# A change to a kernel

A Trainium2 kernel in Tile for eight cores. Each change is traced through the code before it is run; then its result is given, and at the end why.

## The inputs

From the reference program:

~~~python
D_MODEL = 1024
BATCH = 1
SEQ = 512
DEPTH = 2
EPS = 1e-6
D_FF = 2816
RET_HEADS = 4
RET_DK = 128
RET_DV = 256
RET_QK = RET_HEADS * RET_DK
RET_V = RET_HEADS * RET_DV
RET_CHUNK = 128
ROPE_BASE = 10000.0
DIL_CONFIGS = ((128, 1), (512, 4), (2048, 16))
DIL_HEADS_PER_GROUP = 4
DIL_HEADS = DIL_HEADS_PER_GROUP * len(DIL_CONFIGS)
DIL_DH = 128
DIL_WIDTH = DIL_HEADS * DIL_DH
DIL_OUT = DIL_HEADS_PER_GROUP * DIL_DH
N_BUCKETS = 32
MAX_DISTANCE = 1024
NEG = -1e30
IN_SIZES = (RET_QK, RET_QK, RET_V, RET_V, DIL_WIDTH, DIL_WIDTH, DIL_WIDTH, D_MODEL, D_MODEL)
IN_WIDTH = sum(IN_SIZES)
IN_SPLITS = tuple(int(s) for s in np.cumsum(IN_SIZES)[:-1])
kernel_name = "hybrid_retention_dilated_macaron_encoder"
_drawn_inputs = setup_float32
def setup_float32(seed: int = 0) -> dict:
    key = jax.random.key(0)
    ks = jax.random.split(key, 24)
    f32 = jnp.float32
    nrm = lambda k, shape, fan_in: jax.random.normal(k, shape, f32) * (fan_in ** -0.5)
    gain = lambda k, shape: 1.0 + 0.02 * jax.random.normal(k, shape, f32)
    decay_exp = (5.0 + jnp.arange(RET_HEADS, dtype=f32))[None, None, :] + \
        0.25 * jax.random.uniform(ks[9], (DEPTH, 2, RET_HEADS), f32)
    return {
        "x": jax.random.normal(ks[0], (BATCH, SEQ, D_MODEL), f32),
        "rel_bias": 0.2 * jax.random.normal(ks[1], (N_BUCKETS, DIL_HEADS), f32),
        "norm_ffn1": gain(ks[2], (DEPTH, D_MODEL)),
        "ffn1_gate": nrm(ks[3], (DEPTH, D_MODEL, D_FF), D_MODEL),
        "ffn1_up": nrm(ks[4], (DEPTH, D_MODEL, D_FF), D_MODEL),
        "ffn1_down": nrm(ks[5], (DEPTH, D_FF, D_MODEL), D_FF),
        "norm_mix": gain(ks[6], (DEPTH, D_MODEL)),
        "w_in": nrm(ks[7], (DEPTH, D_MODEL, IN_WIDTH), D_MODEL),
        "b_gate": 0.02 * jax.random.normal(ks[8], (DEPTH, 2 * D_MODEL), f32),
        "ret_decay_exp": decay_exp,
        "ret_norm": gain(ks[10], (DEPTH, RET_V)),
        "w_ret_o": nrm(ks[11], (DEPTH, RET_V, D_MODEL), RET_V),
        "dil_q_norm": gain(ks[12], (DEPTH, DIL_DH)),
        "dil_k_norm": gain(ks[13], (DEPTH, DIL_DH)),
        "w_dil_o": nrm(ks[14], (DEPTH, DIL_OUT, D_MODEL), DIL_OUT),
        "w_out": nrm(ks[15], (DEPTH, D_MODEL, D_MODEL), D_MODEL),
        "norm_ffn2": gain(ks[16], (DEPTH, D_MODEL)),
        "ffn2_gate": nrm(ks[17], (DEPTH, D_MODEL, D_FF), D_MODEL),
        "ffn2_up": nrm(ks[18], (DEPTH, D_MODEL, D_FF), D_MODEL),
        "ffn2_down": nrm(ks[19], (DEPTH, D_FF, D_MODEL), D_FF),
    }
def setup_float32(seed=0):
    import zlib
    import numpy as np
    out = dict(_drawn_inputs(seed))
    spreads = {}
    factors = {'rel_bias': 3.463,
     'norm_ffn1': 3.932,
     'norm_mix': 2.862,
     'b_gate': 8.0,
     'ret_norm': 6.281,
     'dil_q_norm': 8.0,
     'dil_k_norm': 8.0,
     'norm_ffn2': 5.128}
    for name, (base, spread) in spreads.items():
        noise = np.random.default_rng([zlib.crc32(name.encode()), seed]).standard_normal(out[name].shape)
        drawn = base * np.exp(spread * noise) if base else spread * noise
        out[name] = __import__('jax').numpy.asarray(drawn.astype(out[name].dtype))
    for name, factor in factors.items():
        out[name] = (out[name] * factor).astype(out[name].dtype)
    return out
def setup_inputs():
    return {k: jnp.asarray(v).astype(jnp.bfloat16) for k, v in setup_float32(0).items()}
~~~

## The kernel

This version passes the check below.

~~~python
import math
import numpy as np
import ml_dtypes
import concourse.bass as bass
from concourse import mybir
BF = mybir.dt.bfloat16
HF = mybir.dt.float16
F32 = mybir.dt.float32
AF = mybir.ActivationFunctionType
OP = mybir.AluOpType
AX = mybir.AxisListType
PSUM = bass.MemoryType.PSUM
DRAM = bass.MemoryType.DRAM
GROUPS = [list(range(8))]
EPS = 1e-6
L = 2
FT = [(0, 128), (128, 128), (256, 96)]
CV0, CRV, CV12, CK0, CRK, CK1, CQ, CRQ, CRG, CGA, CGB = 0, 128, 384, 640, 768, 896, 1152, 1536, 1664, 1920, 2048
WMC = 2176
def input_shard_spec():
    ax = ("core_a", "core_b", "hbm")
    return {
        "ffn1_gate": (None, None, ax),
        "ffn1_up": (None, None, ax),
        "ffn1_down": (None, None, ax),
        "ffn2_gate": (None, None, ax),
        "ffn2_up": (None, None, ax),
        "ffn2_down": (None, None, ax),
        "w_ret_o": (None, None, ax),
        "w_dil_o": (None, None, ax),
        "w_out": (None, None, ax),
    }
def _t5_bucket(rel):
    nb, max_exact = 16, 8
    ret = np.where(rel > 0, nb, 0)
    n = np.abs(rel)
    nf = np.maximum(n, 1).astype(np.float32)
    large = max_exact + (np.log(nf / np.float32(max_exact)) / np.float32(math.log(1024 / max_exact)) * np.float32(nb - max_exact)).astype(np.int32)
    large = np.minimum(large, nb - 1)
    return ret + np.where(n < max_exact, n, large)
def _consts():
    bf = ml_dtypes.bfloat16
    n = np.arange(512)
    t = (n // 128) + 4 * (n % 128)
    hot = np.zeros((2, 35, 7 * 255), np.float32)
    m = np.arange(-127, 128)
    for j in range(2):
        for ph in range(7):
            s = (ph - 2 - j) if ph < 6 else 0
            d = s + 4 * m
            col = ph * 255 + np.arange(255)
            hot[j, _t5_bucket(d), col] = 1.0
            hot[j, 32, col] = np.where(np.abs(d) <= 64, 0.0, -1e30)
            hot[j, 33, col] = np.where((d % 4 == 0) & (np.abs(d) <= 256), 0.0, -1e30)
            hot[j, 34, col] = np.where(d % 16 == 0, 0.0, -1e30)
    inv = (10000.0 ** (-np.arange(64, dtype=np.float32) / 64)).astype(np.float32)
    ang = t[None, :].astype(np.float32) * inv[:, None]
    cs = np.stack([np.concatenate([np.cos(ang)] * 2, 0), np.concatenate([np.sin(ang)] * 2, 0)], 1).astype(np.float32)
    rot = np.zeros((128, 128), np.float32)
    for i in range(64):
        rot[i + 64, i] = -1.0
        rot[i, i + 64] = 1.0
    delta = np.zeros((2, 128, 4, 256), np.float32)
    for j in range(2):
        tq = np.concatenate([t[128 * j:128 * j + 128], t[256 + 128 * j:384 + 128 * j]])
        for kb in range(4):
            tk = t[128 * kb:128 * kb + 128]
            delta[j, :, kb, :] = tq[None, :] - tk[:, None]
    eye = np.eye(128, dtype=np.float32)
    return dict(hot=hot.astype(bf), cs=cs, rot=rot.astype(np.float16), delta=delta.reshape(2, 128, 1024), eye32=eye, eyeh=eye.astype(np.float16), eye=eye.astype(bf), flip=eye[::-1].astype(bf))
def kernel(tc, ins, outs):
    nc = tc.nc
    V, S, T, G, SP = nc.vector, nc.scalar, nc.tensor, nc.gpsimd, nc.sync
    E = mybir.EngineType
    S.preload_act_table_set("natural_log_exp_and_others")
    C = {k: nc.inline_tensor(v, name="c_" + k) for k, v in _consts().items()}
    spid = SP.snap(SP.partition_id())
    sh = nc.s_assert_within(SP.snap(spid >> 1), 0, 3, skip_runtime_bounds_check_because="rank is below 8")
    gpid = G.snap(G.partition_id())
    gh = nc.s_assert_within(G.snap(gpid >> 1), 0, 3, skip_runtime_bounds_check_because="rank is below 8")
    gj = G.snap(gpid & 1, min_val=0, max_val=1)
    vj = V.snap(V.partition_id() & 1, min_val=0, max_val=1)
    from contextlib import ExitStack
    with ExitStack() as es:
        def pool(name, bufs=1, space=None):
            kw = {} if space is None else {"space": space}
            return es.enter_context(tc.tile_pool(name=name, bufs=bufs, **kw))
        cp = pool("const")
        wp = pool("w")
        ap1 = pool("act1")
        ap2 = pool("act2", 2)
        ap3 = pool("act3", 3)
        dr = pool("dram", 1, DRAM)
        pm = pool("pm", 4, PSUM)
        pS = pool("pS", 1, PSUM)
        pt = pool("pt", 1, PSUM)
        def mm(name, shape=(128, 512)):
            return pm.tile(list(shape), F32, name=name, tag="mm")
        es.enter_context(tc.manual_schedule(engines={E.PE, E.Activation, E.DVE, E.SP}))
        xt = []
        xr = ins["x"][0].rearrange("(i r) d -> r i d", r=4)
        for r in range(4):
            a = ap1.tile([128, 1024], BF, name=f"xt{r}", tag=["rt1", "rt2", "PT", "K0V"][r])
            SP.dma_start(out=a[:], in_=xr[r])
            xt.append(a)
        g1a = cp.tile([128, 8], BF, name="g1a")
        S.dma_start(out=g1a[:], in_=ins["norm_ffn1"][0].rearrange("(k p) -> p k", p=128))
        eyeh = cp.tile([128, 128], HF, name="eyeh")
        S.dma_start(out=eyeh[:], in_=C["eyeh"][:, :])
        rbl = cp.tile([35, 3], BF, name="rbl")
        G.dma_start(out=rbl[:], in_=C["eye"][93:128, 125:128])
        hot = ap1.tile([35, 1785], BF, name="hot", tag="XO")
        G.dma_start(out=hot[:], in_=C["hot"][bass.ds(gj, 1), :, :].squeeze(0))
        G.dma_start(out=rbl[0:32, :], in_=ins["rel_bias"].rearrange("b (g h) -> b g h", h=4)[:, :, bass.ds(gh, 1)].squeeze(2))
        de = cp.tile([128, 4], BF, name="de")
        for l in range(L):
            for d in range(2):
                G.dma_start(out=de[:, 2 * l + d:2 * l + d + 1], in_=ins["ret_decay_exp"][l, d, bass.ds(gh, 1)].partition_broadcast(128))
        eye = cp.tile([128, 128], BF, name="eye")
        G.dma_start(out=eye[:], in_=C["eye"][:, :])
        flip = cp.tile([128, 128], BF, name="flip")
        G.dma_start(out=flip[:], in_=C["flip"][:, :])
        eye32 = cp.tile([128, 128], F32, name="eye32")
        G.dma_start(out=eye32[:], in_=C["eye32"][:, :])
        xc = ap1.tile([128, 4, 128], BF, name="xc", tag="Q")
        for r in range(4):
            G.dma_start(out=xc[:, r, :], in_=xr[r][:, bass.ds(gpid * 128, 128)])
        gn = cp.tile([128, 32], F32, name="gn")
        gnb = cp.tile([128, 32], BF, name="gnb")
        GC = {}
        V.memset(gnb[:], 0.0)
        def ld(key, src, n):
            c = ld.c
            for l in range(L):
                GC[key, l] = c + l * (n // L)
            G.dma_start(out=gnb[:, c:c + n], in_=src)
            ld.c += n
        ld.c = 0
        for nm in ("norm_mix", "norm_ffn2", "norm_ffn1"):
            ld(nm, ins[nm][:, bass.ds(gpid * 128, 128)].rearrange("l p -> p l"), 2)
        for nm in ("dil_q_norm", "dil_k_norm"):
            ld(nm, ins[nm].rearrange("l p -> p l"), 2)
        for l in range(L):
            GC["ret", l] = ld.c
            G.dma_start(out=gnb[:, ld.c:ld.c + 2], in_=ins["ret_norm"].rearrange("l (h d p) -> l h p d", h=4, d=2)[l, bass.ds(gh, 1)].squeeze(0))
            ld.c += 2
        for l in range(L):
            GC["b", l] = ld.c
            G.dma_start(out=gnb[:, ld.c:ld.c + 2], in_=ins["b_gate"].rearrange("l (d c p) -> l c p d", d=2, c=8)[l, bass.ds(gpid, 1)].squeeze(0))
            ld.c += 2
        dl = ap1.tile([128, 1024], F32, name="dl", tag="OAD")
        G.dma_start(out=dl[:], in_=C["delta"][bass.ds(gj, 1), :, :].squeeze(0))
        roth = cp.tile([128, 128], HF, name="rot")
        G.dma_start(out=roth[:], in_=C["rot"][:, :])
        cs = cp.tile([128, 2, 512], F32, name="cs")
        G.dma_start(out=cs[:], in_=C["cs"][:, :, :])
        cso = cp.tile([128, 2, 256], F32, name="cso")
        for qb in range(2):
            G.dma_start(out=cso[:, :, 128 * qb:128 * qb + 128], in_=C["cs"][:, :, bass.ds(gj * 128 + 256 * qb, 128)])
        def gcol(nm, l, d=0):
            c = GC[nm, l] + d
            return gn[:, c:c + 1]
        def load_ffn(l, w):
            wg = wp.tile([128, 8, 352], BF, name=f"wg{w}_{l}", tag=f"wg{w}")
            wu = wp.tile([128, 8, 352], BF, name=f"wu{w}_{l}", tag=f"wu{w}")
            wd = wp.tile([128, 8, 3, 128], BF, name=f"wd{w}_{l}", tag=f"wd{w}")
            gs = ins[f"ffn{w}_gate"][l].rearrange("(k p) f -> p k f", p=128)
            us = ins[f"ffn{w}_up"][l].rearrange("(k p) f -> p k f", p=128)
            n = 2 if (l, w) == (0, 1) else 4
            for h in range(0, 8, n):
                SP.dma_start(out=wg[:, h:h + n, :], in_=gs[:, h:h + n, :])
                SP.dma_start(out=wu[:, h:h + n, :], in_=us[:, h:h + n, :])
            ds = ins[f"ffn{w}_down"][l]
            ds = ds.rearrange("(r f) d -> f r d", r=8)
            for m, (o, n) in enumerate(FT):
                SP.dma_start(out=wd[0:n, :, m, :], in_=ds[o:o + n, :, :])
            return wg, wu, wd
        def load_mix(l):
            wm = wp.tile([128, 8, WMC], BF, name=f"wm_{l}", tag="wm")
            ws = ins["w_in"][l].rearrange("(k p) c -> p k c", p=128)
            def ld(dst, n, src):
                SP.dma_start(out=wm[:, :, dst:dst + n], in_=ws[:, :, bass.ds(src, n)])
            dq, dk, dv = 3072, 3072 + 1536, 3072 + 3072
            ld(CRK, 128, sh * 128 + 512)
            ld(CRV, 256, sh * 256 + 1024)
            ld(CV0, 128, sh * 128 + dv)
            ld(CK0, 128, sh * 128 + dk)
            ld(CRQ, 128, sh * 128)
            ld(CRG, 256, sh * 256 + 2048)
            for g in range(3):
                ld(CQ + 128 * g, 128, sh * 128 + dq + 512 * g)
            ld(CK1, 128, sh * 128 + dk + 512)
            ld(CK1 + 128, 128, sh * 128 + dk + 1024)
            ld(CV12, 128, sh * 128 + dv + 512)
            ld(CV12 + 128, 128, sh * 128 + dv + 1024)
            ld(CGA, 128, spid * 128 + 7680)
            ld(CGB, 128, spid * 128 + 8704)
            wro = wp.tile([128, 8, 128], BF, name=f"wro_{l}", tag="wro")
            SP.dma_start(out=wro[:], in_=ins["w_ret_o"][l].rearrange("(k p) c -> p k c", p=128))
            wdo = wp.tile([128, 4, 128], BF, name=f"wdo_{l}", tag="wdo")
            SP.dma_start(out=wdo[:], in_=ins["w_dil_o"][l].rearrange("(k p) c -> p k c", p=128))
            wo = wp.tile([128, 8, 128], BF, name=f"wo_{l}", tag="wo")
            SP.dma_start(out=wo[:], in_=ins["w_out"][l].rearrange("(k p) c -> p k c", p=128))
            return wm, wro, wdo, wo
        wf1 = load_ffn(0, 1)
        wmix = load_mix(0)
        wf2 = load_ffn(0, 2)
        epst = cp.tile([128, 1], F32, name="epst")
        V.memset(epst[:], EPS)
        onet = cp.tile([128, 1], F32, name="onet")
        V.memset(onet[:], 1.0)
        kst = cp.tile([128, 1], F32, name="kst")
        V.memset(kst[:], math.log(128 ** -0.5))
        o1 = cp.tile([128, 128], BF, name="o1")
        V.memset(o1[:], 1.0)
        of32 = cp.tile([128, 128], F32, name="of32")
        V.memset(of32[:], 1.0)
        STT = []
        for hf in range(2):
            a = cp.tile([128, 256], F32, name=f"ST{hf}")
            V.memset(a[:], 0.0)
            STT.append(a)
        o128 = cp.tile([128, 128], BF, name="o128")
        V.memset(o128[:], 1.0 / 128)
        o256 = cp.tile([128, 128], BF, name="o256")
        V.memset(o256[:], 1.0 / 256)
        g1f = cp.tile([128, 8], F32, name="g1f")
        V.tensor_copy(g1f[:], g1a[:])
        XN = ap2.tile([128, 2, 8, 256], HF, name="XN0", tag="XN")
        fb = ap1.tile([3, 1785], BF, name="fb", tag="HA00")
        gp = dr.tile([3, 1785], BF, name="gp")
        def bias_rows():
            for i in range(4):
                w = min(510, 1785 - 510 * i)
                pb = mm(f"pb{i}")
                T.matmul(pb[0:3, 0:w], lhsT=rbl[:], rhs=hot[:, 510 * i:510 * i + w], start=True, stop=True)
                V.tensor_copy(fb[:, 510 * i:510 * i + w], pb[0:3, 0:w])
            G.dma_start(out=gp[:], in_=fb[:])
        for r in range(4):
            junk = ap1.tile([128, 1024], BF, name="junk", tag="OAR")
            ss = ap2.tile([128, 1], F32, name="ss")
            S.activation(junk[:], xt[r][:], AF.Square, accum_out=ss[:])
            S.activation(ss[:], ss[:], AF.Ln, bias=epst[:], scale=1.0 / 1024)
            S.activation(ss[:], ss[:], AF.Exp, scale=-0.5)
            xh = ap2.tile([128, 1024], HF, name="xh", tag="pr")
            V.tensor_scalar(xh[:], xt[r][:], ss[:], None, OP.mult)
            for k4 in range(2):
                ptt = pt.tile([128, 4, 128], HF, name="ptx", tag="pt") if k4 else mm("ptx").bitcast(HF)[:, 0:512].rearrange("p (a b) -> p a b", a=4)
                for k in range(4):
                    kk = 4 * k4 + k
                    T.transpose(ptt[:, k, :], xh[:, 128 * kk:128 * kk + 128], eyeh[:])
                for k in range(4):
                    kk = 4 * k4 + k
                    dst = XN[:, r // 2, kk, (r % 2) * 128:(r % 2) * 128 + 128]
                    if k % 2:
                        V.tensor_scalar(dst, ptt[:, k, :], g1f[:, kk:kk + 1], None, OP.mult)
                    else:
                        S.activation(dst, ptt[:, k, :], AF.Copy, scale=g1f[:, kk:kk + 1])
        xres = cp.tile([128, 512], F32, name="xres")
        lg = cp.tile([128, 4], F32, name="lg")
        lgn = cp.tile([128, 4], F32, name="lgn")
        bt0 = cp.tile([128, 2, 512], BF, name="bt0")
        bt12 = cp.tile([128, 256], BF, name="bt12")
        DT = [cp.tile([128, 4, 256], BF, name=f"DT{l}") for l in range(L)]
        def setup_xres():
            ptt = pt.tile([128, 4, 128], BF, name="ptx", tag="pt")
            for r in range(4):
                T.transpose(ptt[:, r, :], xc[:, r, :], eye[:])
            V.tensor_copy(xres[:], ptt[:].rearrange("p a b -> p (a b)"))
        def setup_small():
            V.tensor_copy(gn[:], gnb[:])
            c0 = GC["dil_q_norm", 0]
            V.tensor_scalar(gn[:, c0:c0 + 2], gn[:, c0:c0 + 2], 128 ** -0.5, None, OP.mult)
            c0 = GC["b", 0]
            V.tensor_scalar(gn[:, c0:c0 + 4], gn[:, c0:c0 + 4], -1.0, None, OP.mult)
            S.activation(lg[:], de[:], AF.Exp, scale=-math.log(2.0))
            S.activation(lg[:], lg[:], AF.Ln, bias=onet[:], scale=-1.0)
            V.tensor_scalar(lgn[:], lg[:], -1.0, None, OP.mult)
        def setup_bias_tiles():
            gpa = gp[:]
            for qb in range(2):
                G.dma_start(out=bt0[:, qb, :].rearrange("p (a b) -> p a b", a=4),
                            in_=bass.AP(gpa.tensor, gpa.offset + (2 - 2 * qb) * 255, [[1, 128], [255, 4], [1, 128]]))
            for g in range(2):
                G.dma_start(out=bt12[:, 128 * g:128 * g + 128],
                            in_=bass.AP(gpa.tensor, gpa.offset + (1 + g) * 1785 + 6 * 255, [[1, 128], [1, 128]]))
        def setup_decay(l, c):
            t1 = ap1.tile([128, 512], F32, name="dt1", tag="eg")
            t2 = ap1.tile([128, 512], F32, name="dt2", tag="tm")
            dc = dl[:, 512 * c:512 * c + 512]
            V.tensor_scalar(t1[:], dc, 0.0, lg[:, 2 * l:2 * l + 1], OP.max, OP.mult)
            V.tensor_scalar(t2[:], dc, 0.0, lgn[:, 2 * l + 1:2 * l + 2], OP.min, OP.mult)
            V.tensor_tensor(t1[:], t1[:], t2[:], OP.add)
            S.activation(DT[l][:, 2 * c:2 * c + 2, :], t1[:].rearrange("p (a b) -> p a b", a=2), AF.Exp, bias=kst[:])
        cnt = [0]
        def uid():
            cnt[0] += 1
            return cnt[0]
        class Exchange:
            def __init__(self, stack, outs_, n):
                self.cc = stack.enter_context(tc.collective(replica_groups=GROUPS, shared_outs=outs_, sems=n))
                self.i = 0
            def send(self, out, in_, pat="R p f -> S p R f", acquire=None):
                sem = self.cc.sems[self.i]
                self.i += 1
                inc = self.cc.remote_dma_broadcast_einops(out, in_, remote_sem=sem, repeat=pat)
                self.cc.wait_inc(sem, inc, acquire=[out if acquire is None else acquire])
        def sigmoid(dst, src, nbias=None):
            if nbias is None:
                S.activation(dst, src, AF.Exp, scale=-1.0)
            else:
                S.activation(dst, src, AF.Exp, bias=nbias, scale=-1.0)
            S.activation(dst, dst, AF.Ln, bias=onet[0:dst.shape[0], :])
            S.activation(dst, dst, AF.Exp, scale=-1.0)
        def hidden(gu, n, hf, m):
            e = ap3.tile([128, 256], F32, name="e")
            sigmoid(e[0:n, :], gu[0:n, 0:256])
            s = ap3.tile([128, 256], F32, name="sg")
            V.tensor_tensor(s[0:n, :], e[0:n, :], gu[0:n, 0:256], OP.mult)
            H = ap1.tile([128, 256], HF, name=f"H{uid()}", tag=f"H{hf}{m}")
            V.scalar_tensor_tensor(H[0:n, :], s[0:n, :], 1.0 / 64, gu[0:n, 256:512], OP.mult, OP.mult)
            return H
        def newXN():
            return ap2.tile([128, 2, 8, 256], HF, name=f"XN{uid()}", tag="XN")
        class Norm:
            def __init__(self, ex, gain, XNn):
                self.ex, self.gain, self.XNn = ex, gain, XNn
                self.sq = {}
            def square(self, hf):
                sq = self.sq[hf] = ap2.tile([128, 256], BF, name="nsq")
                S.activation(sq[:], xres[:, 256 * hf:256 * hf + 256], AF.Square)
            def stats(self, hf):
                st = mm("st")
                T.matmul(st[:, 0:256], lhsT=o1[:], rhs=self.sq[hf][:], start=True, stop=True)
                row = ap2.tile([1, 256], F32, name="row")
                V.tensor_copy(row[:], st[0:1, 0:256])
                self.ex.send(STT[hf][0:8, :], row[:], "R p f -> S (R p) f", acquire=STT[hf][:])
            def apply(self, hf):
                rp = mm("rp")
                T.matmul(rp[:, 0:256], lhsT=of32[:], rhs=STT[hf][:], start=True, stop=True)
                rb = ap2.tile([128, 256], F32, name="rb")
                S.activation(rb[:], rp[:, 0:256], AF.Ln, bias=epst[:], scale=1.0 / 1024)
                S.activation(rb[:], rb[:], AF.Exp, scale=-0.5)
                pl = ap1.tile([128, 256], HF, name=f"pl{uid()}", tag=f"pl{hf}")
                V.scalar_tensor_tensor(pl[:], xres[:, 256 * hf:256 * hf + 256], self.gain, rb[:], OP.mult, OP.mult)
                self.ex.send(self.XNn[:, hf], pl[:])
        def ffn(XN, w, gain, XNn, first=False, FA=None):
            wg, wu, wd = w
            with ExitStack() as st:
                HA = [[ap1.tile([128, 8, 256], HF, name=f"HA{uid()}", tag=f"HA{hf}{m}") for m in range(3)] for hf in range(2)]
                shared = [HA[hf][m][:] for hf in range(2) for m in range(3)]
                if FA is None:
                    ex = Exchange(st, shared + [STT[0][:], STT[1][:], XNn[:, 0], XNn[:, 1]], 10)
                    nx = Norm(ex, gain, XNn)
                else:
                    ex = Exchange(st, shared + [f[:] for f in FA], 8)
                for hf in range(2):
                    if first and hf == 0:
                        gus = [mm("gu") for _ in range(3)]
                        for k in range(8):
                            for m, (o, n) in enumerate(FT):
                                T.matmul(gus[m][0:n, 0:256], lhsT=wg[:, k, o:o + n], rhs=XN[:, hf, k, :], start=k == 0, stop=k == 7, skip_group_check=True)
                                T.matmul(gus[m][0:n, 256:512], lhsT=wu[:, k, o:o + n], rhs=XN[:, hf, k, :], start=False, stop=k == 7, skip_group_check=True)
                    for m, (o, n) in enumerate(FT):
                        if first and hf == 0:
                            gu = gus[m]
                        else:
                            gu = mm("gu")
                            for k in range(8):
                                T.matmul(gu[0:n, 0:256], lhsT=wg[:, k, o:o + n], rhs=XN[:, hf, k, :], start=k == 0, stop=k == 7)
                            for k in range(8):
                                T.matmul(gu[0:n, 256:512], lhsT=wu[:, k, o:o + n], rhs=XN[:, hf, k, :], start=k == 0, stop=k == 7)
                        H = hidden(gu, n, hf, m)
                        ex.send(HA[hf][m][0:n], H[0:n, :], acquire=HA[hf][m][:])
                        if first and hf == 1:
                            if m == 0:
                                setup_xres()
                                setup_small()
                            else:
                                setup_decay(0, m - 1)
                dps = [None, None]
                def down(hf, ms):
                    if dps[hf] is None:
                        dps[hf] = mm("dps")
                    for m in ms:
                        o, n = FT[m]
                        for r in range(8):
                            T.matmul(dps[hf][:, 0:256], lhsT=wd[0:n, r, m, :], rhs=HA[hf][m][0:n, r, :], start=m == 0 and r == 0, stop=m == 2 and r == 7)
                def resid(hf):
                    xs = xres[:, 256 * hf:256 * hf + 256]
                    V.scalar_tensor_tensor(xs, dps[hf][:, 0:256], 32.0, xs, OP.mult, OP.add)
                if FA is None:
                    down(0, (0, 1, 2))
                    resid(0)
                    nx.square(0)
                    down(1, (0,))
                    nx.stats(0)
                    down(1, (1, 2))
                    resid(1)
                    nx.square(1)
                    nx.apply(0)
                    nx.stats(1)
                    nx.apply(1)
                    if first:
                        setup_decay(1, 0)
                        setup_decay(1, 1)
                else:
                    down(0, (0, 1, 2))
                    resid(0)
                    down(1, (0, 1))
                    final(ex, FA, 0)
                    down(1, (2,))
                    resid(1)
                    final(ex, FA, 1)
        ovw = outs[0][0].rearrange("(i r) d -> r i d", r=4)
        def final(ex, FA, hf):
            pf = mm("pf")
            for b in range(2):
                T.transpose(pf[:, 128 * b:128 * b + 128], xres[:, 256 * hf + 128 * b:256 * hf + 128 * b + 128], eye32[:])
            fo = ap1.tile([128, 2, 128], BF, name=f"fo{hf}")
            V.tensor_copy(fo[:].rearrange("p a b -> p (a b)"), pf[:, 0:256])
            ex.send(FA[hf][:], fo[:], "R p b f -> S p b R f")
            for b in range(2):
                SP.dma_start(out=ovw[2 * hf + b], in_=FA[hf][:, b, :, :].rearrange("p r f -> p (r f)"))
        class Rms:
            def __init__(self, src, gain):
                self.src, self.gain, self.n = src, gain, src.shape[1]
                self.sq = ap3.tile([128, 512], BF, name="sq")
                S.activation(self.sq[:, 0:self.n], src, AF.Square)
            def mm(self):
                self.ms = mm("ms")
                T.matmul(self.ms[:, 0:self.n], lhsT=o128[:], rhs=self.sq[:, 0:self.n], start=True, stop=True)
                return self
            def end(self, dst):
                rr = ap2.tile([128, 512], F32, name="rr")
                n = self.n
                S.activation(rr[:, 0:n], self.ms[:, 0:n], AF.Ln, bias=epst[:])
                S.activation(rr[:, 0:n], rr[:, 0:n], AF.Exp, scale=-0.5)
                V.scalar_tensor_tensor(dst, self.src, self.gain, rr[:, 0:n], OP.mult, OP.mult)
        class Rope:
            def __init__(self, src, c, s):
                self.src, self.c, self.s, self.n = src, c, s, src.shape[1]
                self.qs = ap2.tile([128, 512], HF, name="qs")
                S.activation(self.qs[:, 0:self.n], src, AF.Copy)
            def mm(self):
                self.jq = mm("jq")
                T.matmul(self.jq[:, 0:self.n], lhsT=roth[:], rhs=self.qs[:, 0:self.n], start=True, stop=True)
                return self
            def end(self, dst):
                n = self.n
                t1 = ap1.tile([128, 512], F32, name="rt1")
                t2 = ap1.tile([128, 512], F32, name="rt2")
                V.tensor_tensor(t1[:, 0:n], self.src, self.c, OP.mult)
                V.tensor_tensor(t2[:, 0:n], self.jq[:, 0:n], self.s, OP.mult)
                V.tensor_tensor(dst, t1[:, 0:n], t2[:, 0:n], OP.add)
        def mix(l, XN, w, gain, XNn):
            wm, wro, wdo, wo = w
            with ExitStack() as st:
                OAR = [ap1.tile([128, 8, 2, 128], HF, name=f"OAR{qb}", tag=["OAR", "HA10"][qb]) for qb in range(2)]
                OAD = [ap1.tile([128, 8, 128], HF, name=f"OAD{qb}", tag=["OAD", "HA01"][qb]) for qb in range(2)]
                MA = [ap1.tile([128, 8, 256], HF, name=f"MA{jj}", tag=["HA11", "HA12"][jj]) for jj in range(2)]
                ex = Exchange(st, [a[:] for a in OAR + OAD + MA] + [STT[0][:], STT[1][:], XNn[:, 0], XNn[:, 1]], 10)
                nx = Norm(ex, gain, XNn)
                P3 = pS.tile([128, 1536], F32, name="P3a", tag="P3")
                prk, pk, prg = P3[:, 0:512], P3[:, 512:1024], P3[:, 1024:1536]
                XO = ap1.tile([128, 8, 256], HF, name="XO")
                VR = ap1.tile([128, 4, 384], HF, name="VR")
                K0 = ap1.tile([128, 512], HF, name="K0")
                RK = ap1.tile([128, 512], HF, name="RK")
                RQ = ap1.tile([128, 256], HF, name="RQ")
                Q = ap1.tile([128, 3, 256], HF, name="Q")
                K12 = ap1.tile([128, 2, 256], HF, name="K12")
                V12 = ap1.tile([128, 2, 256], HF, name="V12")
                def proj(ps, col, X):
                    for k in range(8):
                        T.matmul(ps, lhsT=wm[:, k, col:col + 128], rhs=X[:, k, :], start=k == 0, stop=k == 7, skip_group_check=True)
                def vrv(b):
                    pv = mm("pv")
                    for k in range(8):
                        T.matmul(pv[:, 0:384], lhsT=XN[:, b // 2, k, (b % 2) * 128:(b % 2) * 128 + 128], rhs=wm[:, k, CV0:CV0 + 384], start=k == 0, stop=k == 7)
                    if b % 2:
                        V.tensor_copy(VR[:, b, :], pv[:, 0:384])
                    else:
                        S.activation(VR[:, b, :], pv[:, 0:384], AF.Copy)
                def own(qb):
                    V.tensor_copy(XO[:, :, 128 * qb:128 * qb + 128], XN[:, qb, :, bass.ds(vj * 128, 128)])
                proj(prk[:, 0:256], CRK, XN[:, 0])
                vrv(0)
                vrv(1)
                own(0)
                proj(pk[:, 0:256], CK0, XN[:, 0])
                proj(prk[:, 256:512], CRK, XN[:, 1])
                rk = Rope(prk, cs[:, 0, :], cs[:, 1, :])
                own(1)
                vrv(2)
                rk.mm().end(RK[:])
                vrv(3)
                prq = mm("prq")
                proj(prq[:, 0:256], CRQ, XO)
                rq = Rope(prq[:, 0:256], cso[:, 0, :], cso[:, 1, :])
                proj(pk[:, 256:512], CK0, XN[:, 1])
                rq.mm().end(RQ[:])
                k0 = Rms(pk, gcol("dil_k_norm", l))
                proj(prg[:, 0:256], CRG, XO)
                k0.mm().end(K0[:])
                PT = ap1.tile([128, 4, 256], BF, name="PT")
                for i in range(2):
                    sp = mm("sp")
                    for kk in range(2):
                        kb = 2 * i + kk
                        T.matmul(sp[:, 256 * kk:256 * kk + 256], lhsT=RK[:, 128 * kb:128 * kb + 128], rhs=RQ[:], start=True, stop=True)
                    V.tensor_tensor(PT[:, 2 * i:2 * i + 2, :], sp[:].rearrange("p (a b) -> p a b", a=2), DT[l][:, 2 * i:2 * i + 2, :], OP.mult)
                proj(prg[:, 256:512], CRG + 128, XO)
                eg = ap1.tile([128, 512], F32, name="eg")
                sigmoid(eg[:], prg)
                pq = mm("pq")
                proj(pq[:, 0:256], CQ, XO)
                ro = mm("ro")
                for d in range(2):
                    for kb in range(4):
                        T.matmul(ro[:, 256 * d:256 * d + 256], lhsT=VR[:, kb, 128 + 128 * d:256 + 128 * d], rhs=PT[:, kb, :], start=kb == 0, stop=kb == 3)
                rsq = ap3.tile([128, 512], BF, name="sq")
                S.activation(rsq[:], ro[:], AF.Square)
                V.tensor_tensor(eg[:], eg[:], prg, OP.mult)
                proj(pq[:, 256:512], CQ + 128, XO)
                ms = mm("ms")
                for d in range(2):
                    T.matmul(ms[:, 0:256], lhsT=o256[:], rhs=rsq[:, 256 * d:256 * d + 256], start=d == 0, stop=d == 1)
                rr = ap2.tile([128, 512], F32, name="rr")
                S.activation(rr[:, 0:256], ms[:, 0:256], AF.Ln, bias=epst[:])
                S.activation(rr[:, 0:256], rr[:, 0:256], AF.Exp, scale=-0.5)
                OBR = ap1.tile([128, 2, 2, 128], HF, name="OBR")
                for d in range(2):
                    tt = ap2.tile([128, 256], F32, name="rtt")
                    V.scalar_tensor_tensor(tt[:], ro[:, 256 * d:256 * d + 256], gcol("ret", l, d), rr[:, 0:256], OP.mult, OP.mult)
                    V.tensor_tensor(OBR[:, :, d, :], tt[:].rearrange("p (a b) -> p a b", a=2), eg[:, 256 * d:256 * d + 256].rearrange("p (a b) -> p a b", a=2), OP.mult)
                for qb in range(2):
                    ex.send(OAR[qb][:].rearrange("p a b c -> p a (b c)"), OBR[:, qb].rearrange("p b c -> p (b c)"))
                q01 = Rms(pq[:], gcol("dil_q_norm", l))
                pq2 = mm("pq2")
                proj(pq2[:, 0:256], CQ + 256, XO)
                q2 = Rms(pq2[:, 0:256], gcol("dil_q_norm", l))
                q01.mm().end(Q[:, 0:2, :].rearrange("p a b -> p (a b)"))
                pk2 = mm("pk2")
                proj(pk2[:, 0:256], CK1, XO)
                q2.mm().end(Q[:, 2, :])
                proj(pk2[:, 256:512], CK1 + 128, XO)
                k12 = Rms(pk2[:], gcol("dil_k_norm", l))
                pv = mm("pv12")
                for b in range(2):
                    for k in range(8):
                        T.matmul(pv[:, 256 * b:256 * b + 256], lhsT=XO[:, k, 128 * b:128 * b + 128], rhs=wm[:, k, CV12:CV12 + 256], start=k == 0, stop=k == 7)
                    if b == 0:
                        k12.mm().end(K12[:].rearrange("p a b -> p (a b)"))
                V.tensor_copy(V12[:].rearrange("p a b -> p (a b)"), pv[:])
                sc = pS.tile([128, 1536], F32, name="sc", tag="P3")
                OBD = ap1.tile([128, 256], HF, name="OBD")
                prs, dens = [], []
                for qb in range(2):
                    qs = slice(128 * qb, 128 * qb + 128)
                    a, b = (0, 512) if qb == 0 else (1024, 768)
                    T.matmul(sc[:, a:a + 512], lhsT=flip[:], rhs=bt0[:, qb, :], start=True, stop=False, skip_group_check=True)
                    T.matmul(sc[:, a:a + 512], lhsT=Q[:, 0, qs], rhs=K0[:], start=False, stop=True, skip_group_check=True)
                    T.matmul(sc[:, b:b + 256], lhsT=flip[:], rhs=bt12[:], start=True, stop=False, skip_group_check=True)
                    T.matmul(sc[:, b:b + 128], lhsT=Q[:, 1, qs], rhs=K12[:, 0, qs], start=False, stop=True, skip_group_check=True)
                    T.matmul(sc[:, b + 128:b + 256], lhsT=Q[:, 2, qs], rhs=K12[:, 1, qs], start=False, stop=True, skip_group_check=True)
                    src = sc[:, 768 * qb:768 * qb + 768]
                    nm = ap2.tile([128, 1], F32, name="nm")
                    V.tensor_reduce(nm[:], src, AX.X, OP.max, negate=True)
                    pr = ap2.tile([128, 768], HF, name="pr")
                    den = ap2.tile([128, 1], F32, name="den")
                    S.activation(pr[:], src, AF.Exp, bias=nm[:], accum_out=den[:])
                    prs.append(pr)
                    dens.append(den)
                EG = ap1.tile([128, 2, 2, 256], F32, name="EG", tag="HA02")
                def gates(hf):
                    pg = mm("pg")
                    proj(pg[:, 0:256], CGA, XN[:, hf])
                    proj(pg[:, 256:512], CGB, XN[:, hf])
                    return pg
                def gsig(hf, pg):
                    for d in range(2):
                        sigmoid(EG[:, hf, d, :], pg[:, 256 * d:256 * d + 256], gcol("b", l, d))
                def soft(qb):
                    V.reciprocal(dens[qb][:], dens[qb][:])
                    V.tensor_scalar(prs[qb][:], prs[qb][:], dens[qb][:], None, OP.mult)
                def pv_(qb):
                    pr = prs[qb]
                    ptp = pt.tile([128, 6, 128], HF, name="ptp", tag="pt")
                    for i in range(6):
                        T.transpose(ptp[:, i, :], pr[:, 128 * i:128 * i + 128], eyeh[:])
                    pts = ap2.tile([128, 6, 128], HF, name="pts")
                    S.activation(pts[:, 0:3, :], ptp[:, 0:3, :], AF.Copy)
                    V.tensor_copy(pts[:, 3:6, :], ptp[:, 3:6, :])
                    return pts
                def ov_(qb, pts):
                    ov = mm("ov")
                    for i in range(6):
                        c = i if qb == 0 else (i - 2) % 6
                        lv = VR[:, c, 0:128] if c < 4 else V12[:, qb, 128 * (c - 4):128 * (c - 4) + 128]
                        T.matmul(ov[:, 0:128], lhsT=lv, rhs=pts[:, i, :], start=i == 0, stop=i == 5)
                    V.tensor_copy(OBD[:, 128 * qb:128 * qb + 128], ov[:, 0:128])
                    ex.send(OAD[qb][:], OBD[:, 128 * qb:128 * qb + 128])
                soft(0)
                soft(1)
                pg0 = gates(0)
                pts0 = pv_(0)
                gsig(0, pg0)
                pg1 = mm("pg")
                proj(pg1[:, 0:256], CGA, XN[:, 1])
                ov_(0, pts0)
                pts1 = pv_(1)
                proj(pg1[:, 256:512], CGB, XN[:, 1])
                ov_(1, pts1)
                gsig(1, pg1)
                P3 = pS.tile([128, 1536], F32, name="P3c", tag="P3")
                py = [P3[:, 512 * jj:512 * jj + 512] for jj in range(2)]
                for jj in range(2):
                    for k in range(8):
                        T.matmul(py[jj][:, 0:256], lhsT=wro[:, k, :], rhs=OAR[jj][:, 2 * (k // 2):2 * (k // 2) + 2, k % 2, :], start=k == 0, stop=k == 7, skip_group_check=True)
                for jj in range(2):
                    for k in range(4):
                        T.matmul(py[jj][:, 256:512], lhsT=wdo[:, k, :], rhs=OAD[jj][:, 2 * k:2 * k + 2, :], start=k == 0, stop=k == 3, skip_group_check=True)
                    tm = ap1.tile([128, 2, 256], F32, name="tm")
                    V.tensor_tensor(tm[:], EG[:, jj], py[jj].rearrange("p (a b) -> p a b", a=2), OP.mult)
                    mg = ap1.tile([128, 256], HF, name=f"mg{jj}")
                    V.tensor_tensor(mg[:], tm[:, 0, :], tm[:, 1, :], OP.add)
                    ex.send(MA[jj][:], mg[:])
                pw = [mm("pw"), mm("pw")]
                def out(jj):
                    for k in range(8):
                        T.matmul(pw[jj][:, 0:256], lhsT=wo[:, k, :], rhs=MA[jj][:, k, :], start=k == 0, stop=k == 7)
                    xs = xres[:, 256 * jj:256 * jj + 256]
                    V.tensor_tensor(xs, xs, pw[jj][:, 0:256], OP.add)
                out(0)
                nx.square(0)
                nx.stats(0)
                out(1)
                nx.square(1)
                nx.apply(0)
                nx.stats(1)
                nx.apply(1)
        bias_rows()
        setup_bias_tiles()
        for l in range(L):
            XM = newXN()
            ffn(XN, wf1, gcol("norm_mix", l), XM, first=l == 0)
            if l + 1 < L:
                wf1 = load_ffn(l + 1, 1)
            X2 = newXN()
            mix(l, XM, wmix, gcol("norm_ffn2", l), X2)
            if l + 1 < L:
                wmix = load_mix(l + 1)
                XN = newXN()
                ffn(X2, wf2, gcol("norm_ffn1", l + 1), XN)
                wf2 = load_ffn(l + 1, 2)
            else:
                FA = [ap1.tile([128, 2, 8, 128], BF, name=f"FA{hf}", tag=["OAR", "OAD"][hf]) for hf in range(2)]
                ffn(X2, wf2, None, None, FA=FA)
~~~

## The check

Each version is built for the chip and then run in the instruction-level simulator with its race detector on. The run must end, and the outputs must be finite and agree with the reference within bounds. A version can fail by a data race, a semaphore race, a deadlock, NaN or inf, wrong values, a read of memory that it has not written, or a refusal by the build. The simulator fills memory that was never written with NaN and refuses most reads of bytes that still belong to an earlier tile. Tile gives a tile its slot at its first write; tiles of one tag take their slots in the order in which the code first writes them, while other ready work may be reordered; a deadlock over slots is found when the kernel is built. The race detector takes semaphore waits and drains, with what follows from them, as order. Queue order serves between TensorE's matmuls and transposes, except in the row-tile case below; on another engine it does not order a compute instruction's write after an earlier compute instruction's read, whatever the distance. It also counts as data races, when nothing orders them, two engines on one PSUM bank and 32-partition quadrant, reads included; two matmuls from different row tiles of one tiling mode into one bank and quadrant; and two Pool instructions in which different Q7 cores both read or both write the same 16 partitions, the cores being counted from each operand's start partition. A wait on an engine's compute instruction covers its earlier compute instructions. Most reads of SBUF or PSUM bytes last written under another tensor's name are refused, padding included.

## Change 1, to the kernel above

~~~diff
--- before.py
+++ after.py
@@ -13,6 +13,7 @@
 DRAM = bass.MemoryType.DRAM
 GROUPS = [list(range(8))]
 EPS = 1e-6
+AHEAD = 3
 L = 2
 FT = [(0, 128), (128, 128), (256, 96)]
 CV0, CRV, CV12, CK0, CRK, CK1, CQ, CRQ, CRG, CGA, CGB = 0, 128, 384, 640, 768, 896, 1152, 1536, 1664, 1920, 2048
@@ -55,7 +56,7 @@
             hot[j, 34, col] = np.where(d % 16 == 0, 0.0, -1e30)
     inv = (10000.0 ** (-np.arange(64, dtype=np.float32) / 64)).astype(np.float32)
     ang = t[None, :].astype(np.float32) * inv[:, None]
-    cs = np.stack([np.concatenate([np.cos(ang)] * 2, 0), np.concatenate([np.sin(ang)] * 2, 0)], 1).astype(np.float32)
+    cs = np.stack([np.concatenate([np.cos(ang)] * 2, 0), np.concatenate([np.sin(ang)] * 2, 0)], 1).astype(np.float16)
     rot = np.zeros((128, 128), np.float32)
     for i in range(64):
         rot[i + 64, i] = -1.0
@@ -67,7 +68,7 @@
             tk = t[128 * kb:128 * kb + 128]
             delta[j, :, kb, :] = tq[None, :] - tk[:, None]
     eye = np.eye(128, dtype=np.float32)
-    return dict(hot=hot.astype(bf), cs=cs, rot=rot.astype(np.float16), delta=delta.reshape(2, 128, 1024), eye32=eye, eyeh=eye.astype(np.float16), eye=eye.astype(bf), flip=eye[::-1].astype(bf))
+    return dict(hot=hot.astype(bf), cs=cs, rot=rot.astype(np.float16), delta=delta.reshape(2, 128, 1024).astype(np.float16), eye32=eye, eyeh=eye.astype(np.float16), eye=eye.astype(bf), flip=eye[::-1].astype(bf))
 def kernel(tc, ins, outs):
     nc = tc.nc
     V, S, T, G, SP = nc.vector, nc.scalar, nc.tensor, nc.gpsimd, nc.sync
@@ -103,10 +104,10 @@
             a = ap1.tile([128, 1024], BF, name=f"xt{r}", tag=["rt1", "rt2", "PT", "K0V"][r])
             SP.dma_start(out=a[:], in_=xr[r])
             xt.append(a)
-        g1a = cp.tile([128, 8], BF, name="g1a")
-        S.dma_start(out=g1a[:], in_=ins["norm_ffn1"][0].rearrange("(k p) -> p k", p=128))
+        g1r = ap1.tile([128, 1024], BF, name="g1r", tag="VR")
+        G.dma_start(out=g1r[:], in_=ins["norm_ffn1"][0].partition_broadcast(128))
         eyeh = cp.tile([128, 128], HF, name="eyeh")
-        S.dma_start(out=eyeh[:], in_=C["eyeh"][:, :])
+        G.dma_start(out=eyeh[:], in_=C["eyeh"][:, :])
         rbl = cp.tile([35, 3], BF, name="rbl")
         G.dma_start(out=rbl[:], in_=C["eye"][93:128, 125:128])
         hot = ap1.tile([35, 1785], BF, name="hot", tag="XO")
@@ -148,18 +149,24 @@
             GC["b", l] = ld.c
             G.dma_start(out=gnb[:, ld.c:ld.c + 2], in_=ins["b_gate"].rearrange("l (d c p) -> l c p d", d=2, c=8)[l, bass.ds(gpid, 1)].squeeze(0))
             ld.c += 2
-        dl = ap1.tile([128, 1024], F32, name="dl", tag="OAD")
+        dl = ap1.tile([128, 1024], HF, name="dl", tag="OAD")
         G.dma_start(out=dl[:], in_=C["delta"][bass.ds(gj, 1), :, :].squeeze(0))
         roth = cp.tile([128, 128], HF, name="rot")
         G.dma_start(out=roth[:], in_=C["rot"][:, :])
-        cs = cp.tile([128, 2, 512], F32, name="cs")
+        cs = cp.tile([128, 2, 512], HF, name="cs")
         G.dma_start(out=cs[:], in_=C["cs"][:, :, :])
-        cso = cp.tile([128, 2, 256], F32, name="cso")
+        cso = cp.tile([128, 2, 256], HF, name="cso")
         for qb in range(2):
             G.dma_start(out=cso[:, :, 128 * qb:128 * qb + 128], in_=C["cs"][:, :, bass.ds(gj * 128 + 256 * qb, 128)])
         def gcol(nm, l, d=0):
             c = GC[nm, l] + d
             return gn[:, c:c + 1]
+        queue = []
+        def wload(out, in_):
+            one = SP.dma_start(out=out, in_=in_)
+            if len(queue) >= AHEAD:
+                tc.add_manual_dep(one.ins, queue[-AHEAD].name, mybir.DependencyInfo(mybir.DependencyClass.Sync, mybir.DependencyReason.DATA), reason="few weight loads in flight")
+            queue.append(one.ins)
         def load_ffn(l, w):
             wg = wp.tile([128, 8, 352], BF, name=f"wg{w}_{l}", tag=f"wg{w}")
             wu = wp.tile([128, 8, 352], BF, name=f"wu{w}_{l}", tag=f"wu{w}")
@@ -168,18 +175,18 @@
             us = ins[f"ffn{w}_up"][l].rearrange("(k p) f -> p k f", p=128)
             n = 2 if (l, w) == (0, 1) else 4
             for h in range(0, 8, n):
-                SP.dma_start(out=wg[:, h:h + n, :], in_=gs[:, h:h + n, :])
-                SP.dma_start(out=wu[:, h:h + n, :], in_=us[:, h:h + n, :])
+                wload(wg[:, h:h + n, :], gs[:, h:h + n, :])
+                wload(wu[:, h:h + n, :], us[:, h:h + n, :])
             ds = ins[f"ffn{w}_down"][l]
             ds = ds.rearrange("(r f) d -> f r d", r=8)
             for m, (o, n) in enumerate(FT):
-                SP.dma_start(out=wd[0:n, :, m, :], in_=ds[o:o + n, :, :])
+                wload(wd[0:n, :, m, :], ds[o:o + n, :, :])
             return wg, wu, wd
         def load_mix(l):
             wm = wp.tile([128, 8, WMC], BF, name=f"wm_{l}", tag="wm")
             ws = ins["w_in"][l].rearrange("(k p) c -> p k c", p=128)
             def ld(dst, n, src):
-                SP.dma_start(out=wm[:, :, dst:dst + n], in_=ws[:, :, bass.ds(src, n)])
+                wload(wm[:, :, dst:dst + n], ws[:, :, bass.ds(src, n)])
             dq, dk, dv = 3072, 3072 + 1536, 3072 + 3072
             ld(CRK, 128, sh * 128 + 512)
             ld(CRV, 256, sh * 256 + 1024)
@@ -196,15 +203,14 @@
             ld(CGA, 128, spid * 128 + 7680)
             ld(CGB, 128, spid * 128 + 8704)
             wro = wp.tile([128, 8, 128], BF, name=f"wro_{l}", tag="wro")
-            SP.dma_start(out=wro[:], in_=ins["w_ret_o"][l].rearrange("(k p) c -> p k c", p=128))
+            wload(wro[:], ins["w_ret_o"][l].rearrange("(k p) c -> p k c", p=128))
             wdo = wp.tile([128, 4, 128], BF, name=f"wdo_{l}", tag="wdo")
-            SP.dma_start(out=wdo[:], in_=ins["w_dil_o"][l].rearrange("(k p) c -> p k c", p=128))
+            wload(wdo[:], ins["w_dil_o"][l].rearrange("(k p) c -> p k c", p=128))
             wo = wp.tile([128, 8, 128], BF, name=f"wo_{l}", tag="wo")
-            SP.dma_start(out=wo[:], in_=ins["w_out"][l].rearrange("(k p) c -> p k c", p=128))
+            wload(wo[:], ins["w_out"][l].rearrange("(k p) c -> p k c", p=128))
             return wm, wro, wdo, wo
         wf1 = load_ffn(0, 1)
         wmix = load_mix(0)
-        wf2 = load_ffn(0, 2)
         epst = cp.tile([128, 1], F32, name="epst")
         V.memset(epst[:], EPS)
         onet = cp.tile([128, 1], F32, name="onet")
@@ -224,8 +230,6 @@
         V.memset(o128[:], 1.0 / 128)
         o256 = cp.tile([128, 128], BF, name="o256")
         V.memset(o256[:], 1.0 / 256)
-        g1f = cp.tile([128, 8], F32, name="g1f")
-        V.tensor_copy(g1f[:], g1a[:])
         XN = ap2.tile([128, 2, 8, 256], HF, name="XN0", tag="XN")
         fb = ap1.tile([3, 1785], BF, name="fb", tag="HA00")
         gp = dr.tile([3, 1785], BF, name="gp")
@@ -235,27 +239,31 @@
                 pb = mm(f"pb{i}")
                 T.matmul(pb[0:3, 0:w], lhsT=rbl[:], rhs=hot[:, 510 * i:510 * i + w], start=True, stop=True)
                 V.tensor_copy(fb[:, 510 * i:510 * i + w], pb[0:3, 0:w])
-            G.dma_start(out=gp[:], in_=fb[:])
-        for r in range(4):
+        def norm0(r):
             junk = ap1.tile([128, 1024], BF, name="junk", tag="OAR")
             ss = ap2.tile([128, 1], F32, name="ss")
             S.activation(junk[:], xt[r][:], AF.Square, accum_out=ss[:])
             S.activation(ss[:], ss[:], AF.Ln, bias=epst[:], scale=1.0 / 1024)
             S.activation(ss[:], ss[:], AF.Exp, scale=-0.5)
             xh = ap2.tile([128, 1024], HF, name="xh", tag="pr")
-            V.tensor_scalar(xh[:], xt[r][:], ss[:], None, OP.mult)
+            V.scalar_tensor_tensor(xh[:], xt[r][:], ss[:], g1r[:], OP.mult, OP.mult)
+            return xh
+        def turn0(r, xh):
             for k4 in range(2):
-                ptt = pt.tile([128, 4, 128], HF, name="ptx", tag="pt") if k4 else mm("ptx").bitcast(HF)[:, 0:512].rearrange("p (a b) -> p a b", a=4)
+                ptt = mm("ptx").bitcast(HF)[:, 0:512].rearrange("p (a b) -> p a b", a=4)
                 for k in range(4):
                     kk = 4 * k4 + k
                     T.transpose(ptt[:, k, :], xh[:, 128 * kk:128 * kk + 128], eyeh[:])
-                for k in range(4):
-                    kk = 4 * k4 + k
-                    dst = XN[:, r // 2, kk, (r % 2) * 128:(r % 2) * 128 + 128]
-                    if k % 2:
-                        V.tensor_scalar(dst, ptt[:, k, :], g1f[:, kk:kk + 1], None, OP.mult)
-                    else:
-                        S.activation(dst, ptt[:, k, :], AF.Copy, scale=g1f[:, kk:kk + 1])
+                dst = XN[:, r // 2, 4 * k4:4 * k4 + 4, (r % 2) * 128:(r % 2) * 128 + 128]
+                if k4:
+                    V.tensor_copy(dst, ptt)
+                else:
+                    S.activation(dst, ptt, AF.Copy)
+        xhs = {0: norm0(0)}
+        for r in range(4):
+            if r < 3:
+                xhs[r + 1] = norm0(r + 1)
+            turn0(r, xhs[r])
         xres = cp.tile([128, 512], F32, name="xres")
         lg = cp.tile([128, 4], F32, name="lg")
         lgn = cp.tile([128, 4], F32, name="lgn")
@@ -277,12 +285,13 @@
             S.activation(lg[:], lg[:], AF.Ln, bias=onet[:], scale=-1.0)
             V.tensor_scalar(lgn[:], lg[:], -1.0, None, OP.mult)
         def setup_bias_tiles():
+            SP.dma_start(out=gp[:], in_=fb[:])
             gpa = gp[:]
             for qb in range(2):
-                G.dma_start(out=bt0[:, qb, :].rearrange("p (a b) -> p a b", a=4),
+                SP.dma_start(out=bt0[:, qb, :].rearrange("p (a b) -> p a b", a=4),
                             in_=bass.AP(gpa.tensor, gpa.offset + (2 - 2 * qb) * 255, [[1, 128], [255, 4], [1, 128]]))
             for g in range(2):
-                G.dma_start(out=bt12[:, 128 * g:128 * g + 128],
+                SP.dma_start(out=bt12[:, 128 * g:128 * g + 128],
                             in_=bass.AP(gpa.tensor, gpa.offset + (1 + g) * 1785 + 6 * 255, [[1, 128], [1, 128]]))
         def setup_decay(l, c):
             t1 = ap1.tile([128, 512], F32, name="dt1", tag="eg")
@@ -376,6 +385,8 @@
                             if m == 0:
                                 setup_xres()
                                 setup_small()
+                                bias_rows()
+                                setup_bias_tiles()
                             else:
                                 setup_decay(0, m - 1)
                 dps = [None, None]
@@ -640,11 +651,11 @@
                 nx.apply(0)
                 nx.stats(1)
                 nx.apply(1)
-        bias_rows()
-        setup_bias_tiles()
         for l in range(L):
             XM = newXN()
             ffn(XN, wf1, gcol("norm_mix", l), XM, first=l == 0)
+            if l == 0:
+                wf2 = load_ffn(0, 2)
             if l + 1 < L:
                 wf1 = load_ffn(l + 1, 1)
             X2 = newXN()
~~~

### Trace

1. The diff, hunk by hunk.
- `AHEAD = 3`, a new constant.
- `cs` and `delta` constants become fp16; tiles `cs`, `cso`, `dl` become `HF`.
- `g1a` and `g1f` go; `g1r` [128,1024] BF is loaded on G under tag `"VR"`. The `eyeh` load moves from S to G.
- `wload` wraps the SP weight loads and adds a manual dependency on the load three back.
- `wf2 = load_ffn(0, 2)` moves after the first `ffn`.
- The prologue norm splits into `norm0` and `turn0`; the gain goes before the transpose; all `ptx` tiles of `turn0` use tag `mm`.
- The `gp` store and the bias-tile loads move from G to SP, inside `setup_bias_tiles`.
- `bias_rows()` and `setup_bias_tiles()` move from before the layer loop into `ffn`, at `first and hf == 1`, `m == 0`. They touch tiles `fb` (tag `"HA00"`), `hot` (tag `"XO"`), `pb0` to `pb3` (tag `mm`, 4 slots).

2. fp16 constants. `delta` holds differences of t, at most 511 in size, and fp16 is exact for integers to 2048. The cosine and sine tables lose about 2^-11 relative, comparable to `qs`, already fp16. The DMAs are fp16 into `HF`, so no cast reaches a queue that cannot do it. `V.tensor_scalar(t1[:], dc, 0.0, lg[...], OP.max, OP.mult)` reads fp16 and writes F32 in SBUF, which VectorE may do, its compute being FP32 internally. No fault here.

3. `g1r`. Tag `VR` has one slot: 4·384·2 = 3072 bytes for `VR`, 1024·2 = 2048 for `g1r`. It is written by the G DMA before `norm0(0)` reads it, and its last read is in `norm0(3)`. The next tile under `VR` is first written in `vrv(0)` of layer 0's mix, long after on every engine. `V.scalar_tensor_tensor(xh[:], xt[r][:], ss[:], g1r[:], OP.mult, OP.mult)` has two SBUF tensors and a pointer scalar, all starting at partition 0, so the different-quadrant hang does not arise. The gain varies along d, which is the free axis before the transpose, so the product is the same.

4. `turn0`. Each `ptx` view is 4·128 fp16, 1024 bytes of one bank. The transposes write at even, 4-byte-aligned runs. The one evacuation per tile has shape [128,4,128] on both sides: V for `k4 == 1`, S for `k4 == 0`. `xh` has tag `pr` with two slots: `norm0(r+1)` is written before `turn0(r)`. At r = 1, `xh` 2 takes the slot of `xh` 0, whose transposes were issued in `turn0(0)` earlier in code. At r = 2, `xh` 3 takes the slot of `xh` 1, read by `turn0(1)`, also earlier. No cycle there.

5. `wload`. At the fourth load the dependency goes to the first (`queue[-3]`), then each load to the one three before. SP issues them in that order, so waiting for an older load closes no loop if the first argument is the waiting instruction. The implementation of `add_manual_dep` is not printed. Moving `wf2` gives fresh tags `wg2`, `wu2`, `wd2`, first read by layer 0's second `ffn`, after the load is issued.

6. Moved `bias_rows`. Who holds the slot of `fb`? The unchanged line is `fb = ap1.tile([3, 1785], BF, name="fb", tag="HA00")`, and `ap1` has one buffer per tag. In `ffn`, `HA[0][0]` is made with `tag=f"HA{hf}{m}"`, also `HA00`. Before the change `fb` was written and stored to `gp` ahead of the first `ffn`, so its slot was free when the first send wrote `HA[0][0]`. After the change the order in code is: `ex.send(HA[0][0]...)` at hf = 0, m = 0, then `V.tensor_copy(fb[:, 0:510], ...)` at hf = 1, m = 0. Since a slot is given at first write, in code order, `HA[0][0]` takes `HA00` first and `fb` waits for its release.

7. When is `HA[0][0]` released? Its last reader is `T.matmul(dps[hf][:, 0:256], lhsT=wd[0:n, r, m, :], rhs=HA[hf][m][0:n, r, :], ...)` with hf = 0, m = 0, in `down(0, (0, 1, 2))`. That call stands after the whole hf loop. PE, Activation, DVE and SP are under `tc.manual_schedule`, so their instructions keep code order.

8. Can PE reach `down(0)` while V waits on `fb`? PE order at hf = 1: `gu` m = 0, the `setup_xres` transposes, four `pb` matmuls, `gu` m = 1, `gu` m = 2, then `down(0)`. The `mm` tag has 4 slots. `pb0`, `pb1`, `pb2`, `pb3` fill them once `gu` m = 0 and the earlier ones are consumed. Each `pb` is freed only by its own `V.tensor_copy(fb[...], pb[0:3, 0:w])`. The first of these waits for `HA00`. So `gu` m = 1, the next `mm` tile, has no slot, PE stops before it, and `down(0)` is never issued.

9. The circle: the copy into `fb` waits for the release of `HA[0][0]`; that waits for the `down(0)` matmuls; these follow `gu` m = 1 on PE; `gu` m = 1 waits for a `pb` slot; the `pb` slot waits for the copy into `fb`. Might another order on V break it? V is held to code order, and the copies are the only readers of the `pb` tiles, so reordering would not free `pb0` without writing `fb`. Even with more `mm` slots, V would sit at the copy and the H products for m = 1 and 2, behind it on V, would release no `gu`. A reuse of `HA00` without waiting is not open, as the slot still holds a live tile.

10. Remaining places. `hot` stays in `XO` until `bias_rows`, and the `XO` tile is first written in `own(0)` of the mix, after it in code. `rbl` is filled by two earlier G DMAs. `setup_bias_tiles` on SP stores `gp` and then reads it through hand-built access patterns; the tile framework tracks those on `gpa.tensor`, as DRAM read after write. `dl` under `OAD` is last read in `setup_decay(1, 1)`, before the `OAD` sends of the mix. SBUF shrinks on `cs` and `cso`, so space does not tighten.

11. Weighing. The only fault found is certain on every schedule: `fb` asks for the `HA00` slot inside the `ffn` whose own `HA[0][0]` holds it until a later matmul on PE that cannot be reached. The cycle over slots is met when the kernel is built, before any value or race could appear. The version is expected to fail as a deadlock.

Verdict before the run: it deadlocks (chance of passing: 3 in 100).

### Result

The version deadlocked.

~~~text
concourse.bass_interp.DeadlockException: Deadlock detected!
Tile gu_470 (needed by I-471, InstMatmult from kernel.py::379) is waiting for a slot of tag 'mm' of pool 'pm' (bufs=4); all of that tag's slots are held by pb0_453, pb1_456, pb2_459, pb3_462.
Tile fb_238 (needed by I-455, InstTensorCopy from kernel.py::241) is waiting for a slot of tag 'HA00' of pool 'act1' (bufs=1); all of that tag's slots are held by HA2_324.
If the tiles on a line above must be live at the same time, raise bufs= for their tag or give some of them another tag.
Core 0, ins I-458, InstTensorCopy from kernel.py::241 deadlocked waiting for instruction I-455, InstTensorCopy from kernel.py::241 to start in instruction I-458
Core 0, ins I-461, InstTensorCopy from kernel.py::241 deadlocked waiting for instruction I-458, InstTensorCopy from kernel.py::241 to start in instruction I-461
Core 0, ins I-465, InstDMACopy from kernel.py::288 deadlocked waiting for instruction I-464, InstTensorCopy from kernel.py::241 to complete in instruction I-465
Core 0, ins I-465, InstDMACopy from kernel.py::288 deadlocked waiting for instruction I-455, InstTensorCopy from kernel.py::241 to complete in instruction I-465
Core 0, ins I-466, InstDMACopy from kernel.py::291 deadlocked waiting for instruction I-465, InstDMACopy from kernel.py::288 to complete in instruction I-466
Core 0, ins I-467, InstDMACopy from kernel.py::291 deadlocked waiting for instruction I-465, InstDMACopy from kernel.py::288 to complete in instruction I-467
Core 0, ins I-467, InstDMACopy from kernel.py::291 deadlocked waiting for instruction I-466, InstDMACopy fr
~~~

## Trying a fix

Trace steps 6 to 9 found this. `HA2_324` is `HA[0][0]`, holding `HA00`; `fb_238` is wanted by copy I-455, and `pb0_453` to `pb3_462` keep `gu_470` from I-471. `fb` needs a slot no tile of this `ffn` holds: `OAR` is idle from the last `junk` until `mix`.

~~~diff
--- before.py
+++ after.py
@@ -232,5 +232,5 @@
         V.memset(o256[:], 1.0 / 256)
         XN = ap2.tile([128, 2, 8, 256], HF, name="XN0", tag="XN")
-        fb = ap1.tile([3, 1785], BF, name="fb", tag="HA00")
+        fb = ap1.tile([3, 1785], BF, name="fb", tag="OAR")
         gp = dr.tile([3, 1785], BF, name="gp")
         def bias_rows():
~~~

The first writes under `OAR` become the four `junk` tiles, `fb`, then `OAR[0]` in `mix`. `junk` is done before `bias_rows`, and the `gp` store on SP ends the use of `fb` before `mix`. The slot already has 4096 bytes against 3570, so space does not grow. The copies then drain `pb0` to `pb3`. What remains is a fault hidden behind the deadlock, such as the manual dependencies or the moved SP loads; none was found. Chance of passing: 84 in 100.

The patched version passed the check.

The run confirms that the borrowed slot was the only fault that the check meets; the patched version was not run on a chip. The patch cures it: `fb` now takes a slot free at that point, and every part of the change stays. The next holder of that slot, `OAR[0]` in `mix`, now also waits for the `gp` store. The other hunks passed together, and none was tested alone.

## Why change 1 failed

A slot is given at a tile's first write, and tiles of one tag are first written in code order, as the check's description says. That a slot stays held until its tile's last access is inferred; it fits the holders that the message lists.

In the first kernel `bias_rows()` and `setup_bias_tiles()` ran before the layer loop, so `fb` was written and stored before any tile of an `ffn` asked for `HA00`.

On a chip. The build stops while the instructions are being ordered, so no program exists and nothing reaches a chip.

The trace in hindsight. Steps 6 to 9 decided it, and their circle holds. Step 9's remark about more `mm` slots is too broad: with seven (four `pb`, two `gu`, one `dps`) PE could, by the printed order, reach `down(0)` and finish with `HA[0][0]` without any copy into `fb`. Seven would not fit as the pools stand, though: `pm` with four banks, `pS` with three and `pt` with one already fill the eight of PSUM. Step 5 rested on the unprinted `add_manual_dep`; the patched version keeps those lines and passes, as it does with the fp16 tables, `g1r` and the `gp` store on SP.

To carry over. When setup work moves later in a Tile kernel, list each tag its tiles borrow and check whether other tiles, now written first, hold all of that tag's slots while a use of theirs still to come stands behind work that waits for the moved code.
